# A change to a kernel

A Trainium2 kernel in Tile. Each change is traced through the code before it is run; then its result is given, and at the end why.

## The inputs

From the reference program:

~~~python
D_MODEL = 1024
BATCH = 1
SEQ = 256
DEPTH = 2
CHUNK = 64
N_MIXERS = 2
N_CONV_LAYERS = (DEPTH + 1) // 2
N_MLA_LAYERS = DEPTH // 2
D_FF = 2816
FFN_RES_WEIGHT = 0.5
CONV_WIDTH = 31
N_HEADS = 8
QK_NOPE = 128
QK_ROPE = 64
V_HEAD = 128
Q_LORA = 512
KV_LORA = 256
ROPE_THETA = 10000.0
Q_BLOCK = 128
RMS_EPS = 1e-6
POS_OFFSET_MAX = 65536
DEPTH_2 = 1
HEAD_DIM = 64
A_Q_HEADS = 8
A_KV_HEADS = 2
A_GROUP = A_Q_HEADS // A_KV_HEADS
WINDOW = 128
BLOCK = 128
B_HEADS = 4
B_VDIM = 2 * HEAD_DIM
A_WIDTH = A_Q_HEADS * HEAD_DIM
B_WIDTH = B_HEADS * B_VDIM
D_FF_2 = 256 * ((8 * D_MODEL // 3 + 255) // 256)
EPS = 1e-6
N_MOD = 9
NEG = -1e30
SPLIT_SIZES = (
    A_Q_HEADS * HEAD_DIM,
    A_KV_HEADS * HEAD_DIM,
    A_KV_HEADS * HEAD_DIM,
    B_HEADS * 2 * HEAD_DIM,
    B_HEADS * 2 * HEAD_DIM,
    B_HEADS * B_VDIM,
    D_MODEL,
    D_MODEL,
)
IN_COLS = sum(SPLIT_SIZES)
SPLIT_POINTS = tuple(int(v) for v in np.cumsum(SPLIT_SIZES)[:-1])
def setup_inputs(seed=0):
    out = dict(first_inputs(seed))
    for name, value in second_inputs(seed + 1).items():
        if name != "x":
            out[name + "_2"] = value
    return out
def setup_inputs(seed=0):
    import zlib
    import numpy as np
    out = dict(_drawn_inputs(seed))
    spreads = {}
    factors = {'ffn_norm1': 4.725,
     'mix_norm': 4.169,
     'ffn_norm2': 5.732,
     'conv_norm': 3.846,
     'mla_q_norm': 8.0,
     'mla_kv_norm': 8.0,
     'final_norm': 2.741,
     'b_mod_2': 3.325,
     'norm_ffn1_2': 8.0,
     'norm_mix_2': 8.0,
     'qn_a_2': 22.528,
     'kn_a_2': 22.292,
     'sink_a_2': 8.0,
     'qn_b_2': 8.0,
     'kn_b_2': 8.0,
     'lam_q1_2': 64.0,
     'lam_k1_2': 64.0,
     'lam_q2_2': 8.0,
     'lam_k2_2': 8.0,
     'subln_b_2': 64.0,
     'norm_ffn2_2': 24.612}
    for name, (base, spread) in spreads.items():
        noise = np.random.default_rng([zlib.crc32(name.encode()), seed]).standard_normal(out[name].shape)
        drawn = base * np.exp(spread * noise) if base else spread * noise
        out[name] = __import__('jax').numpy.asarray(drawn.astype(out[name].dtype))
    for name, factor in factors.items():
        out[name] = (out[name] * factor).astype(out[name].dtype)
    return out
~~~

## The kernel

This version passes the check below. Parts that the changes do not touch are left out, as marked.

~~~python
from contextlib import ExitStack, contextmanager
import numpy as np
import concourse.bass as bass
import concourse.tile as tile
from concourse import mybir
from concourse.masks import make_identity
from concourse._compat import with_exitstack
F32 = mybir.dt.float32
F32R = mybir.dt.float32r
BF16 = mybir.dt.bfloat16
I32 = mybir.dt.int32
AF = mybir.ActivationFunctionType
ALU = mybir.AluOpType
AX = mybir.AxisListType
PSUM = bass.MemoryType.PSUM
P = 128
S = 256
D = 1024
NF = 11
UN = 2048
KW = 31
EPS = 1e-6
LAM0 = 0.8 - 0.6 * 1.0
NEG = -1e30
R_RAW, R_HI, R_LO, R_W2 = 4, 16, 16, 8
class Build:
    def __init__(self, ctx, tc, a):
        self.tc, self.nc, self.a = tc, tc.nc, a
        pool = lambda name, **kw: ctx.enter_context(tc.tile_pool(name=name, bufs=1, **kw))
        self.sb = pool("sb")
        self.ps = pool("ps", space=PSUM)
        self.pinned = False
        self.last = None
        self.n = 0
        self.gtag = "wk"
        self.flip = 0
    def t(self, shape, dt=F32, tag=None, bufs=1, pool=None):
        self.n += 1
        return (pool or self.sb).tile(shape, dt, tag=tag, bufs=bufs, name=f"{tag}_{self.n}")
    def bank(self, shape=(P, 512), tag="wk", dt=F32):
        return self.t(list(shape), dt, tag=tag, bufs=4, pool=self.ps)
    def small(self, w=1):
        return self.t([P, w], tag=f"sm{w}", bufs=8)
    def raw(self, src, w=UN, step=UN):
        r = self.t([P, UN], tag="raw", bufs=R_RAW)
        for i in range(0, w, step):
            s = slice(i, min(i + step, w))
            self.nc.sync.dma_start(out=r[:, s], in_=src[:, s])
        return r
    def unit(self, src, n=512, pool=None):
        r = self.raw(src, 4 * n)
        return [self.piece(r, i, n, pool) for i in range(4)]
    def piece(self, r, i, n=512, pool=None):
        hi = self.t([P, 512], F32R, tag="whi", bufs=R_W2 if pool else R_HI, pool=pool)
        lo = self.t([P, 512], F32R, tag="wlo", bufs=R_W2 if pool else R_LO, pool=pool)
        u = hi[:, :n], lo[:, :n]
        self.split(*u, r[:, i * n : i * n + n])
        return u
    def split(self, hi, lo, src, scale=None):
        nc = self.nc
        if scale is None:
            i = nc.scalar.copy(hi, src)
            j = nc.vector.tensor_tensor(out=lo, in0=src, in1=hi.bitcast(F32), op=ALU.subtract)
        else:
            i = nc.scalar.mul(hi, src, scale)
            j = nc.vector.scalar_tensor_tensor(
                out=lo, in0=src, scalar=scale, in1=hi.bitcast(F32), op0=ALU.mult, op1=ALU.subtract
            )
        self.last = i, j
    @contextmanager
    def in_turn(self):
        with ExitStack() as s:
            for i in self.last:
                s.enter_context(self.tc.issue_after(i.ins))
            yield
    def pin(self, i):
        return self.tc.keep_in_program_order(i) if self.pinned else i
    def matmul(self, *args, **kw):
        return self.pin(self.nc.tensor.matmul(*args, **kw))
    def transpose(self, out, src, ident):
        return self.pin(self.nc.tensor.transpose(out, src, ident))
    def mm3(self, out, a, b, start, stop):
        mm = self.matmul
        mm(out, a[0], b[0], start=start, stop=False)
        mm(out, a[0], b[1], start=False, stop=False)
        mm(out, a[1], b[0], start=False, stop=stop)
    def bcast(self, src, w, tag, bufs=1, pool=None):
        t = self.t([P, w], tag=tag, bufs=bufs, pool=pool)
        self.nc.sync.dma_start(out=t, in_=src.partition_broadcast(P))
        return t
    def rsqrt_mean(self, ssq, n, w=1):
        v = self.small(w)
        self.nc.vector.tensor_scalar(
            out=v, in0=ssq, scalar1=1.0 / n, scalar2=EPS, op0=ALU.mult, op1=ALU.add
        )
        return self.pow_half(v, w)
    def pow_half(self, v, w=1):
        r = self.small(w)
        self.nc.gpsimd.tensor_tensor(
            out=r, in0=v, in1=self.mhalf[:, :1].to_broadcast([P, w]), op=ALU.pow
        )
        return r
    def sum_squares(self, src, n, scale=1.0):
        ssq = self.small()
        junk = self.t([P, 512], tag="junk").bitcast(BF16)
        self.nc.scalar.activation(junk[:, :n], src, AF.Square, scale=scale, accum_out=ssq)
        return ssq
    def rstd(self, src, n, scale=1.0):
        return self.rsqrt_mean(self.sum_squares(src, n, scale), n)
    def rstd_row(self, h):
        nc = self.nc
        a, b = (self.sum_squares(h[:, q * 512 : q * 512 + 512], 512) for q in range(2))
        v = self.small()
        nc.vector.tensor_scalar(
            out=v, in0=a, scalar1=1.0 / D, scalar2=EPS, op0=ALU.mult, op1=ALU.add
        )
        nc.vector.scalar_tensor_tensor(
            out=v, in0=b, scalar=1.0 / D, in1=v, op0=ALU.mult, op1=ALU.add
        )
        return self.pow_half(v)
    def transposed(self, src, nk, hi, lo):
        for k0 in range(0, nk, 4):
            m = min(4, nk - k0)
            pt = self.bank((P, 4, P))
            for k in range(m):
                self.transpose(
                    pt[:, k, :], src[:, (k0 + k) * P : (k0 + k + 1) * P], self.ident
                )
            self.split(hi[:, k0 : k0 + m, :], lo[:, k0 : k0 + m, :], pt[:, :m, :])
    def gained(self, src, x, gain, banks=2, tag="wk"):
        pt = [self.bank((P, 4, P), tag=tag) for _ in range(banks)]
        at = lambda k: pt[k % banks][:, k // banks, :]
        for k in range(8):
            self.transpose(at(k), src[:, k * P : k * P + P], self.ident)
        return [
            lambda k=k: self.split(x[0][:, k, :], x[1][:, k, :], at(k), gain[:, k : k + 1])
            for k in range(8)
        ]
    def xpair(self, t):
        return (
            self.t([P, 8, P], F32R, tag=f"xh{t}"),
            self.t([P, 8, P], F32R, tag=f"xl{t}"),
        )
    def turn_in(self, t, y, gain=None):
        def post():
            self.x[t] = x = self.xpair(t)
            if gain is None:
                return self.transposed(y, 8, *x)
            for split in self.gained(y, x, gain):
                split()
        return post
    def flush(self):
        for post in self.pending:
            post()
        self.pending = []
    def prep(self, t, gain):
        self.rs[t] = self.rstd_row(self.h[t])
        return self.turn_in(t, self.h[t], gain)
    def start(self, units, gain):
        nc, x = self.nc, self.a["x"]
        dma = nc.sync.dma_start
        raw, pieces = [], [[], []]
# ... lines 163 to 168 left out
        self.x = [self.xpair(t) for t in range(2)]
        def split(*steps):
            for f in steps:
                with self.in_turn() if self.last else ExitStack():
                    f()
        def piece(i):
            return lambda: pieces[i].append(self.piece(raw[i], len(pieces[i])))
# ... lines 176 to 181 left out
        ps = [self.cols(0, pieces, 512, ks=range(4))]
# ... lines 183 to 185 left out
        ps.append(self.cols(1, pieces, 512, ks=range(4)))
# ... lines 187 to 191 left out
    def warm_pe(self, n):
        ps = self.bank()
        for _ in range(n):
            self.matmul(ps, self.zeros[:, :P], self.zeros, start=True, stop=True)
    def scaled(self, y, src, scale):
        for q in range(2):
            s = slice(q * 512, q * 512 + 512)
            self.nc.vector.tensor_mul(y[:, s], src[:, s], scale[:, s])
    def shifted(self, y, r, shift):
        for q in range(2):
            s = slice(q * 512, q * 512 + 512)
            self.nc.vector.scalar_tensor_tensor(
                out=y[:, s], in0=y[:, s], scalar=r[:, :1], in1=shift[:, s],
                op0=ALU.mult, op1=ALU.add,
            )
    def prep_mod(self, t, scale, shift):
        y = self.t([P, D], tag="y", bufs=2)
        r = self.rstd_row(self.h[t])
        self.scaled(y, self.h[t], scale)
        self.shifted(y, r, shift)
        self.rs[t] = None
        return self.turn_in(t, y)
    def between(self, t, scale, shift):
        nc = self.nc
        y = self.t([P, D], tag="y", bufs=2)
# ... lines 217 to 235 left out
    def cols(self, t, units, n, ps=None, ks=range(8)):
        if ps is None:
            ps = self.bank(tag=self.gtag)
        for k in ks:
            a = tuple(x[:, k, :] for x in self.x[t])
            self.mm3(ps[:, :n], a, units[k // 4][k % 4], k == 0, k == 7)
        return ps
    def rows(self, acc, a, unit, start, stop):
        for nh in range(2):
            for kk in range(2):
                self.mm3(
                    acc[nh], tuple(x[:, kk, :] for x in a), unit[2 * kk + nh],
                    start and kk == 0, stop and kk == 1,
                )
    def ffn(self, w, finish, after, mid=None, slow=False, begun=None):
        nc, tc = self.nc, self.tc
        with tc.tile_pool(name=f"ffn{self.n}", bufs=1) as fp:
# ... lines 253 to 256 left out
            def up(j):
                u[j] = [self.unit(w[3 * j + i]) for i in range(2)]
            def down_in(j):
                w2[j] = self.unit(w[3 * j + 2], pool=fp)
            def load(j):
                up(j)
                down_in(j)
            def gate(j, t, ps):
                sc = 1.0 if self.rs[t] is None else self.rs[t][:, :1]
                sg = self.t([P, 256], tag="sg", bufs=2, pool=fp)
                nc.scalar.activation(sg, ps[:, :256], AF.Silu, scale=sc)
                g[j, t] = self.t([P, 256], tag="gg", bufs=3, pool=fp)
                nc.vector.scalar_tensor_tensor(
                    out=g[j, t], in0=ps[:, 256:], scalar=sc, in1=sg, op0=ALU.mult, op1=ALU.mult
                )
            def gu(j, t):
                gate(j, t, self.cols(t, u[j], 512))
            def turn(j, t):
                hi = self.t([P, 2, P], F32R, tag=f"gh{t}", bufs=2, pool=fp)
                lo = self.t([P, 2, P], F32R, tag=f"gl{t}", bufs=2, pool=fp)
                self.transposed(g[j, t], 2, hi, lo)
                g[j, t] = hi, lo
            def down(j, t):
                self.rows(acc[t], g[j, t], w2[j], j == 0, j == NF - 1)
# ... lines 281 to 334 left out
            if slow:
                post()
    def out_rows(self, x, units, finish, after, mid=None):
        acc, done, post = {}, [0, 0], []
        def step(order):
            for c in order:
                if c in "pm":
                    (post[0] if c == "p" else mid)()
                    continue
                t = int(c)
                if t not in acc:
                    acc[t] = [self.bank(tag="acc") for _ in range(2)]
                i = done[t]
                z = tuple(v[:, 2 * i : 2 * i + 2] for v in x[t])
                self.rows(acc[t], z, units[i], i == 0, i == 3)
                done[t] += 1
                if i == 3:
                    finish(t, acc[t])
                    (self.pending if t else post).append(after(t))
        return step
    def add_whole(self, t, acc):
        for nh in range(2):
            s = slice(nh * 512, nh * 512 + 512)
            self.nc.vector.tensor_add(self.h[t][:, s], acc[nh], self.h[t][:, s])
    def add_half(self, t, acc):
        for nh in range(2):
            s = slice(nh * 512, nh * 512 + 512)
            self.nc.vector.scalar_tensor_tensor(
                out=self.h[t][:, s], in0=acc[nh], scalar=0.5, in1=self.h[t][:, s],
                op0=ALU.mult, op1=ALU.add,
            )
    def setup(self):
        nc, a = self.nc, self.a
        self.h = [self.t([P, D], tag=f"h{t}") for t in range(2)]
        self.x, self.rs, self.pending = {}, {}, []
        self.zeros = self.t([P, 1024], BF16, tag="y", bufs=2)[:, :512]
        nc.vector.memset(self.zeros, 0.0)
        self.ident = self.t([P, P], tag="ident")
        make_identity(nc, self.ident)
        self.mhalf = self.t([P, 1], tag="mhalf")
        nc.gpsimd.memset(self.mhalf, -0.5)
        self.warm(AF.Silu)
        ones = self.t([P, P], tag="ones")
        nc.gpsimd.memset(ones, 1.0)
        self.ones = ones
        self.onesr = self.t([P, P], F32R, tag="onesr")
        nc.vector.tensor_copy(self.onesr, ones)
        self.identb = self.t([P, P], BF16, tag="identb")
        nc.vector.tensor_copy(self.identb, self.ident)
    def warm(self, func):
        w = self.small()
        self.nc.scalar.activation(w, self.mhalf, func)
    def gain(self, name):
        g = self.t([P, 8], tag="gcol", bufs=2)
        self.nc.sync.dma_start(out=g, in_=self.a[name])
        return g
    def copy(self, out, src):
        self.flip ^= 1
        if self.flip:
            self.nc.scalar.copy(out, src)
        else:
            self.nc.vector.tensor_copy(out, src)
    def rotary(self):
        nc, a = self.nc, self.a
        pos_i = self.t([P, 4], I32, tag="pos_i")
        for i, name in enumerate(("positions", "positions_2")):
            nc.sync.dma_start(
                out=pos_i[:, 2 * i : 2 * i + 2], in_=a[name][0].rearrange("(t p) -> p t", p=P)
            )
# ... lines 404 to 406 left out
        with self.tc.tile_pool(name="rot", bufs=1) as rp:
# ... lines 408 to 415 left out
            nc.vector.tensor_scalar(
                out=k, in0=ang, scalar1=0.15915494309189535, scalar2=big, op0=ALU.mult, op1=ALU.add
            )
            nc.vector.tensor_scalar(out=k, in0=k, scalar1=big, scalar2=None, op0=ALU.subtract)
            c1, c2 = 6.28125, 253.0 / 131072.0
            c3 = 6.283185307179586 - c1 - c2
            src = ang
            for c in (c1, c2, c3):
                nc.vector.scalar_tensor_tensor(
                    out=r, in0=k, scalar=-c, in1=src, op0=ALU.mult, op1=ALU.add
                )
                src = r
            lim = 3.1415925
            nc.vector.tensor_scalar(
                out=r, in0=r, scalar1=lim, scalar2=-lim, op0=ALU.min, op1=ALU.max
            )
            self.sin = self.t([P, 2, 2, 32], tag="sin")
            self.cos = self.t([P, 2, 2, 32], tag="cos")
            nc.scalar.activation(self.sin.rearrange("p a b c -> p (a b c)"), r, AF.Sin)
            nc.vector.scalar_tensor_tensor(
                out=k, in0=r, scalar=-1.0, in1=r, op0=ALU.mult, op1=ALU.max
            )
            nc.vector.tensor_scalar(
                out=k, in0=k, scalar1=-1.0, scalar2=1.5707963267948966, op0=ALU.mult, op1=ALU.add
            )
            nc.scalar.activation(self.cos.rearrange("p a b c -> p (a b c)"), k, AF.Sin)
    def conv(self, after):
        nc, tc, a = self.nc, self.tc, self.a
        with tc.tile_pool(name="conv", bufs=1) as cp:
            T = lambda shape, tag, dt=F32, bufs=1: self.t(shape, dt, tag=tag, bufs=bufs, pool=cp)
            wdw = T([P, 8, KW], "wdw")
            nc.sync.dma_start(out=wdw, in_=a["dw"])
            gch = T([P, 8], "gch")
            nc.sync.dma_start(out=gch, in_=a["conv_g"])
            pad = KW - 1
            ut = T([P, 8, pad + S], "ut")
            nc.gpsimd.memset(ut[:, :, :pad], 0.0)
            vt = T([P, 8, S], "vt")
            def taps_pe(c):
                ps = self.bank()
                for k in range(KW):
                    dg = T([P, P], "dg", bufs=4)
                    nc.scalar.activation(dg, self.ident, AF.Copy, scale=wdw[:, c, k : k + 1])
                    self.matmul(
                        ps[:, :S], dg, ut[:, c, k : k + S], start=k == 0, stop=k == KW - 1
                    )
                nc.scalar.copy(vt[:, c, :], ps[:, :S])
            def taps_dve(cs):
                for k in range(KW):
                    for c in cs:
                        v, src, w = vt[:, c, :], ut[:, c, k : k + S], wdw[:, c, k : k + 1]
                        if k == 0:
                            nc.scalar.activation(v, src, AF.Copy, scale=w)
                        else:
                            nc.vector.scalar_tensor_tensor(
                                out=v, in0=src, scalar=w, in1=v, op0=ALU.mult, op1=ALU.add
                            )
            us, un, half = {}, {}, {}
            def load(j):
                un[j] = [self.unit(a["pw1"][2 * j + i]) for i in range(2)]
            def glu(j, t):
                ps = self.cols(t, un[j], 512)
                if t not in half:
                    half[t] = self.small()
                    nc.vector.tensor_scalar(
                        out=half[t], in0=self.rs[t], scalar1=0.5, scalar2=None, op0=ALU.mult
                    )
                r = half[t][:, :1]
                sg = T([P, 256], "sg", bufs=2)
                nc.scalar.activation(sg, ps[:, 256:], AF.Tanh, scale=r)
                us[j, t] = T([P, 256], "u", bufs=4)
                nc.scalar.mul(us[j, t], ps[:, :256], r)
                nc.vector.scalar_tensor_tensor(
                    out=us[j, t], in0=sg, scalar=1.0, in1=us[j, t], op0=ALU.add, op1=ALU.mult
                )
            def turn(j, t):
                pt = self.bank((P, 4, P))
                for c in range(2):
                    self.transpose(pt[:, c, :], us[j, t][:, c * P : c * P + P], self.ident)
                nc.scalar.copy(
                    ut[:, 2 * j : 2 * j + 2, pad + t * P : pad + t * P + P], pt[:, :2, :]
                )
            load(0)
            load(1)
            glu(0, 0)
            glu(1, 0)
            self.flush()
            turn(0, 0)
            glu(0, 1)
            turn(1, 0)
            glu(1, 1)
            turn(0, 1)
            for j in (2, 3):
                load(j)
                glu(j, 0)
                turn(j - 1, 1)
                glu(j, 1)
                turn(j, 0)
            ssq = [self.bank(tag="acc") for _ in range(2)]
            ms = T([P, 2], "ms")
            squared = []
            def squares(c):
                sq = T([P, S], "sq", bufs=4)
                nc.scalar.activation(sq, vt[:, c, :], AF.Square)
                squared.append(c)
                for t in range(2):
                    self.matmul(
                        ssq[t][:, :1], sq[:, t * P : t * P + P], self.ones[:, :1],
                        start=len(squared) == 1, stop=len(squared) == 8,
                    )
            taps_pe(3)
            turn(3, 1)
            taps_pe(5)
            taps_dve((0, 1))
            for c in (0, 1, 3):
                squares(c)
            taps_pe(7)
            taps_dve((2, 4, 6))
            for c in (5, 2, 4, 6, 7):
                squares(c)
            uw = [self.unit(a["pw2"][0])]
            rb = T([P, S], "rb")
            prb = self.bank()
            for t in range(2):
                nc.vector.tensor_scalar(
                    out=ms[:, t : t + 1], in0=ssq[t][:, :1], scalar1=1.0 / D, scalar2=EPS,
                    op0=ALU.mult, op1=ALU.add,
                )
            r = self.pow_half(ms, 2)
            for t in range(2):
                rr = T([P, P], "rr", bufs=2)
                nc.vector.tensor_scalar(
                    out=rr, in0=self.ones, scalar1=r[:, t : t + 1], scalar2=None, op0=ALU.mult
                )
                self.matmul(
                    prb[:, t * P : t * P + P], rr, self.ident, start=True, stop=True
                )
            nc.vector.tensor_copy(rb, prb[:, :S])
            zh, zl = T([P, 8, S], "zh", F32R), T([P, 8, S], "zl", F32R)
            zs = [[z[:, :, t * P : t * P + P] for z in (zh, zl)] for t in range(2)]
            for c in range(8):
                z = T([P, S], "z", bufs=3)
                nc.vector.tensor_mul(z, vt[:, c, :], rb)
                nc.scalar.activation(z, z, AF.Silu, scale=gch[:, c : c + 1])
                self.split(zh[:, c, :], zl[:, c, :], z)
                if c == 1:
                    spread = self.last[1]
            with self.tc.issue_after(spread.ins):
                uw += [self.unit(a["pw2"][i]) for i in range(1, 4)]
            self.out_rows(zs, uw, self.add_whole, after)("0101001p1")
    def rope(self, out, x, cc, ss, heads, tmp):
        nc = self.nc
        v = lambda ap: ap.rearrange("p (h f d) -> p h f d", h=heads, f=2)
        bc = lambda tab, i: tab[:, i : i + 1, :].to_broadcast([P, heads, 32])
        for i in range(2):
            nc.vector.tensor_tensor(
                out=v(out)[:, :, i, :], in0=v(x)[:, :, i, :], in1=bc(cc, i), op=ALU.mult
            )
            nc.vector.tensor_tensor(
                out=v(tmp)[:, :, i, :], in0=v(x)[:, :, 1 - i, :], in1=bc(ss, i), op=ALU.mult
            )
        nc.vector.tensor_add(out, out, tmp)
    def to_heads(self, dst, src, t, m):
        pt = self.bank((P, 4, P))
        for i in range(m):
            self.transpose(pt[:, i, :], src[:, i * P : i * P + P], self.ident)
        self.copy(dst[:, :m, t * P : t * P + P], pt[:, :m, :])
    def mla(self, after):
        nc, tc, a = self.nc, self.tc, self.a
        mm = self.matmul
        scale = float((128 + 64) ** -0.5)
        with tc.tile_pool(name="mla", bufs=1) as mp:
            T = lambda shape, tag, dt=F32, bufs=1: self.t(shape, dt, tag=tag, bufs=bufs, pool=mp)
            gq = self.bcast(a["mla_q_norm"][0], 512, "gq", pool=mp)
            gkv = self.bcast(a["mla_kv_norm"][0], 256, "gkv", pool=mp)
            neg = T([1, 64], "neg", BF16)
            nc.gpsimd.memset(neg, NEG)
            early = T([1, P], "early", BF16)
            nc.gpsimd.memset(early[:, :64], 1.0)
            nc.gpsimd.memset(early[:, 64:], 0.0)
            ss = T([P, 2, 2, 32], "ss")
            cc = T([P, 2, 2, 32], "cc")
# ... lines 598 to 608 left out
            self.gtag = "acc"
            ua = [self.unit(a["wa"][i]) for i in range(2)]
            ub = [self.unit(a["wa"][2 + i], 320) for i in range(2)]
            uq = self.unit(a["wq_rope"][0])
            uv = self.unit(a["wkv"][1])
            def latent(t, src, g, n, dst):
                r = self.rs[t][:, :1]
                both = self.small()
                nc.vector.tensor_mul(both, self.rstd(src, n, scale=r), r)
                c = self.t([P, D], tag="y", bufs=2)
                nc.vector.scalar_tensor_tensor(
                    out=c[:, :n], in0=src, scalar=both[:, :1], in1=g, op0=ALU.mult, op1=ALU.mult
                )
                s = slice(t * P, t * P + P)
                return lambda: self.transposed(
                    c[:, :n], n // P, dst[0][:, :, s], dst[1][:, :, s]
                )
            def in_q(t):
                return latent(t, self.cols(t, ua, 512)[:, :512], gq, 512, cq)
            def in_kv(t):
                pb = self.cols(t, ub, 320)
                turn = latent(t, pb[:, :256], gkv, 256, ckv)
                kx = T([P, 64], "kx")
                nc.scalar.mul(kx, pb[:, 256:320], self.rs[t][:, :1])
# ... lines 633 to 636 left out
                def post():
                    turn()
                    self.to_heads(krt, kr, t, 1)
                return post
            def q_rope(t):
                ps = self.bank(tag="acc")
                for k in range(4):
                    self.mm3(
                        ps, tuple(x[:, k, t * P : t * P + P] for x in cq), uq[k], k == 0, k == 3
                    )
                qr = self.t([P, D], tag="y", bufs=2)[:, :512]
                tmp = self.t([P, 512], tag="junk")
                self.rope(qr, ps, cc[:, t], ss[:, t], 8, tmp)
                return lambda: self.to_heads(qrt, qr, t, 4)
            v = [T([P, D], f"v{t}") for t in range(2)]
            def values_in(t):
                for nh in range(2):
                    ps = self.bank(tag="acc")
                    for k in range(2):
                        self.mm3(
                            ps, tuple(x[:, k, t * P : t * P + P] for x in ckv),
                            uv[2 * k + nh], k == 0, k == 1,
                        )
                    self.copy(v[t][:, nh * 512 : nh * 512 + 512], ps)
            def head_t(dst, hd, piece, nk, x):
                ps = self.bank((P, 2, S), tag="acc")
                o = hd % 4 * P
                for k in range(nk):
                    self.mm3(
                        ps[:, 0, :], tuple(w[:, o : o + P] for w in piece(k)),
                        tuple(c[:, k, :] for c in x), k == 0, k == nk - 1,
                    )
                self.copy(dst[:, hd, :], ps[:, 0, :])
# ... lines 670 to 693 left out
            def query(hd):
                head_t(qnt, hd, lambda k: un[hd // 4][k], 4, cq)
            def softmax(hd):
# ... lines 697 to 731 left out
                pr[hd] = p
            def turn(hd):
                pt = self.bank((P, 4, P))
                for i in range(3):
                    self.transpose(pt[:, i, :], pr[hd][:, i * P : i * P + P], self.ident)
                pts[hd] = T([P, 3, P], "pT", bufs=2)
                self.copy(pts[hd], pt[:, :3, :])
            def values(hd):
                po = self.bank(tag="acc" if hd < 4 else "wk")
                hs = slice(hd * P, hd * P + P)
                mm(po[:, :S], v[0][:, hs], pts[hd][:, :2, :], start=True, stop=False)
                mm(po[:, P:S], v[1][:, hs], pts[hd][:, 2, :], start=False, stop=True)
                for t in range(2):
                    s = slice(t * P, t * P + P)
                    self.split(xs[t][0][:, hd, :], xs[t][1][:, hd, :], po[:, s])
# ... lines 747 to 771 left out
    def mod_setup(self, ctx):
        nc, a = self.nc, self.a
        c = self.t([P, 8], tag="c")
        nc.sync.dma_start(out=c, in_=a["c"])
        self.cact = self.t([P, 8], tag="cact")
        nc.scalar.activation(self.cact, c, AF.Silu)
        dram = ctx.enter_context(
            self.tc.tile_pool(name="mods", bufs=1, space=bass.MemoryType.DRAM)
        )
        self.mods = [dram.tile([1, 512], F32, name=f"mod{i}") for i in range(18)]
# ... lines 782 to 784 left out
        acc = self.t([P, 512], tag="macc", pool=self.fp)
# ... lines 786 to 801 left out
        ps = self.bank()
        self.matmul(ps, self.onesr, hi, start=True, stop=False)
        self.matmul(ps, self.onesr, lo, start=False, stop=True)
# ... lines 805 to 820 left out
    def mod_load(self, part, which):
        v = self.t([P, D], tag=("msh", "msc", "gain")[which], pool=(self.mp, self.mp, self.sb)[which])
        for half in range(2):
            self.nc.sync.dma_start(
                out=v[:, half * 512 : half * 512 + 512],
                in_=self.mods[6 * part + 2 * which + half][0].partition_broadcast(P),
            )
        return v
    def add_gated(self, t, acc, out=None):
        nc = self.nc
        for nh in range(2):
            s = slice(nh * 512, nh * 512 + 512)
            y = self.t([P, D], tag="y", bufs=2)[:, :512]
            nc.vector.tensor_mul(y, acc[nh], self.gate[:, s])
            nc.vector.tensor_add(self.h[t][:, s], self.h[t][:, s], y)
            if out is not None:
                nc.sync.dma_start(out=out[t * P : t * P + P, s], in_=self.h[t][:, s])
    def mix_setup(self):
        nc, a = self.nc, self.a
        T = lambda shape, tag, dt=F32, bufs=1: self.t(shape, dt, tag=tag, bufs=bufs, pool=self.mp)
# ... lines 841 to 880 left out
    def mix(self, after):
        nc, tc, a = self.nc, self.tc, self.a
        mm = self.matmul
        with tc.tile_pool(name="mix", bufs=1) as mp:
            T = lambda shape, tag, dt=F32, bufs=1: self.t(shape, dt, tag=tag, bufs=bufs, pool=mp)
# ... lines 886 to 907 left out
            def rotated(src, w, heads, name, t, dst):
                cc, ss = tabs[name]
                y = self.t([P, D], tag="y", bufs=2)
                self.rope(y[:, :w], src, cc[:, t], ss[:, t], heads, y[:, 512 : 512 + w])
                return lambda: self.to_heads(dst, y[:, :w], t, w // P)
            def normed_keys(src, w, heads, name, t, dst):
                r = inverse_rms(src, w, heads)
                xn = T([P, 2 * 2 * S], "pb", bufs=2)
                nc.vector.tensor_tensor(
                    out=xn[:, :w].rearrange("p (h d) -> p h d", h=heads),
                    in0=src.rearrange("p (h d) -> p h d", h=heads),
                    in1=r.unsqueeze(2).to_broadcast([P, heads, 64]), op=ALU.mult,
                )
                return rotated(xn[:, :w], w, heads, name, t, dst)
            def normed_queries(src, name, t, dst, rq):
                post = rotated(src, 512, 8, name, t, dst)
                nc.vector.tensor_copy(rq[:, t], inverse_rms(src, 512, 8, True))
                return post
# ... lines 926 to 930 left out
            def win(i, w=512):
                return [self.unit(a["win"][2 * i + k], w) for k in range(2)]
            units = {}
            def load(i, w=512):
                units[i] = win(i, w)
            rqa, rqb = (T([P, 2, 8], n) for n in ("rqa", "rqb"))
            def queries(i, name, dst, rq, t):
                return normed_queries(self.cols(t, units[i], 512), name, t, dst, rq)
            def keys_b(t):
                return normed_keys(self.cols(t, units[1], 512), 512, 8, "kn_b_2", t, kb)
            def values_b(t):
                self.copy(vb[t], self.cols(t, units[2], 512))
            def keys_a(t):
                ps = self.cols(t, units[4], 256)
                self.copy(va[t], ps[:, P : 2 * P])
                return normed_keys(ps[:, :P], P, 2, "kn_a_2", t, ka)
            sig = [T([P, 2 * D], f"sig{t}") for t in range(2)]
            def gates(i, t):
                ps = self.cols(t, units[5 + i], 512)
                nc.scalar.activation(sig[t][:, i * 512 : i * 512 + 512], ps, AF.Tanh, scale=0.5)
# ... lines 951 to 968 left out
            def exps(ps, nm, rq):
                p = T([P, 2, 2, S], "pb", bufs=2)
                sums = self.small(4)
                for i in range(2):
                    for t in range(2):
                        j = slice(2 * i + t, 2 * i + t + 1)
                        nc.scalar.activation(
                            p[:, i, t, :], ps[i][:, t, :], AF.Exp, bias=nm[:, j],
                            scale=rq[:, t, i : i + 1], accum_out=sums[:, j],
                        )
                return p, sums
            def by_head(mx):
                return mx.rearrange("p (i t) -> p i t", i=2)
            def turned(p):
                pt = self.bank((P, 2, 2, P))
                for t in range(2):
                    for kt in range(2):
                        self.transpose(
                            pt[:, kt, t, :], p[:, t, kt * P : kt * P + P], self.ident
                        )
                at = T([P, 2, 2, P], "pt", bufs=3)
                self.copy(at, pt)
                return at
# ... lines 992 to 1014 left out
            def turn_b(hd):
                pr["b", hd] = turned(pr["b", hd][:, 0])
            def out_b(hd):
                at = pr["b", hd]
                po = self.bank((P, 2, 2, P), tag="acc")
                for t in range(2):
                    for kt in range(2):
                        mm(po[:, 0, t, :], at[:, kt, t, :], vb[kt][:, hd * P : hd * P + P],
                           start=kt == 0, stop=kt == 1)
                self.copy(qb[:, hd].rearrange("p (t d) -> p t d", t=2), po[:, 0])
# ... lines 1025 to 1046 left out
            def turn_a(j):
                pr["a", j] = [turned(pr["a", j][:, i]) for i in range(2)]
            def out_a(j):
                po = self.bank(tag="acc")
                for i in range(2):
                    at = pr["a", j][i]
                    for kt in range(2):
                        mm(po[64 * i : 64 * i + 64, :S], va[kt][:, 64 * i : 64 * i + 64],
                           at[:, kt], start=kt == 0, stop=kt == 1)
                self.copy(qa[:, j], po[:, :S])
# ... lines 1057 to 1072 left out
            def branch(br, t, units):
                acc = [self.bank(tag="acc") for _ in range(2)]
                for i in range(2):
                    z = tuple(x[:, 4 * br + 2 * i : 4 * br + 2 * i + 2] for x in xs[t])
                    self.rows(acc, z, units[i], i == 0, i == 1)
                for nh in range(2):
                    s = slice(br * D + nh * 512, br * D + nh * 512 + 512)
                    nc.vector.scalar_tensor_tensor(
                        out=sig[t][:, s], in0=sig[t][:, s], scalar=1.0, in1=acc[nh],
                        op0=ALU.add, op1=ALU.mult,
                    )
            def branch_in(br):
                return [self.unit(a["wbr"][2 * br + i]) for i in range(2)]
            def split_a(t):
                self.split(xs[t][0][:, :4], xs[t][1][:, :4], qa[:, :, t * P : t * P + P])
            def merge(t):
                nc.vector.tensor_add(sig[t][:, :D], sig[t][:, :D], sig[t][:, D:])
                return lambda: self.transposed(sig[t][:, :D], 8, *m[t])
# ... lines 1091 to 1168 left out
            branch(0, 1, ubr[0])
            m[1] = self.xpair(1)
            mg1_turn = merge(1)
            self.gtag = "wk"
            self.out_rows(m, uw, self.add_gated, after, mg1_turn)("00m00111p1")
@with_exitstack
def tile_kernel(ctx, tc, a, out):
    b = Build(ctx, tc, a)
    nc = tc.nc
    b.setup()
    def then(gain):
        return lambda t: b.prep(t, gain)
    def mods(first, count, then=None):
        def mid(j):
            if j == 3 and then:
                then()
            if j % 2 == 0 and j // 2 <= count:
                b.mod_group(first + j // 2 - 1)
        return mid
    def modulated(part):
        shift, scale = b.mod_load(part, 0), b.mod_load(part, 1)
        return lambda t: b.prep_mod(t, scale, shift)
    g = b.gain("ffn_norm1_0")
    begun = b.start([a["f0"][i] for i in range(2)], g)
    with b.in_turn():
        b.mod_setup(ctx)
    g = b.gain("mix_norm_0")
    b.ffn(a["f0"], b.add_half, then(g), mods(0, 4, b.rotary), begun=begun)
    g = b.gain("ffn_norm2_0")
    b.conv(then(g))
    g = b.gain("ffn_norm1_1")
    b.ffn(a["f1"], b.add_half, then(g), mods(4, 4))
# ... lines 1201 to 1205 left out
    b.mp = ctx.enter_context(tc.tile_pool(name="mod", bufs=1))
    shift, scale = b.mod_load(0, 0), b.mod_load(0, 1)
    b.ffn(a["f3"], b.add_half, lambda t: b.between(t, scale, shift), mods(12, 3), slow=True)
    b.gate = b.mod_load(0, 2)
    b.mix_setup()
    b.ffn(a["f4"], b.add_gated, modulated(1), mods(15, 3), slow=True)
    b.gate = b.mod_load(1, 2)
    b.mix(modulated(2))
    b.gate = b.mod_load(2, 2)
    b.ffn(a["f5"], lambda t, acc: b.add_gated(t, acc, out[0]), lambda t: lambda: None)
def pack_gu(w1, w3):
    u = [w.reshape(2, 4, P, NF, 256) for w in (w1, w3)]
    return np.stack(u, axis=4).transpose(3, 0, 2, 1, 4, 5).reshape(NF, 2, P, UN)
def pack_rows(w):
    k = w.shape[0] // 256
    return w.reshape(k, 2, P, D).transpose(0, 2, 1, 3).reshape(k, P, UN)
def pack_cols(w, n=512):
    k, c = w.shape[0] // 512, w.shape[1] // n
    u = w.reshape(k, 4, P, c, n).transpose(3, 0, 2, 1, 4).reshape(c * k, P, 4 * n)
    return np.pad(u, ((0, 0), (0, 0), (0, UN - 4 * n)))
def pack_ffn(w1, w3, w2):
    return np.concatenate([pack_gu(w1, w3), pack_rows(w2)[:, None]], axis=1).reshape(
        3 * NF, P, UN
    )
def pack(i):
    o = {}
    for n in (
        "x", "positions", "positions_2", "mla_q_norm", "mla_kv_norm", "final_norm", "b_mod_2", "norm_ffn1_2", "norm_mix_2", "norm_ffn2_2",
        "qn_a_2", "kn_a_2", "qn_b_2", "kn_b_2", "lam_q1_2", "lam_k1_2", "lam_q2_2", "lam_k2_2",
        "subln_b_2",
    ):
        o[n] = np.asarray(i[n])
    i = {k: np.asarray(v) for k, v in i.items()}
    for n in ("ffn_norm1", "mix_norm", "ffn_norm2"):
        for l in range(2):
            o[f"{n}_{l}"] = i[n][l].reshape(8, P).T
    f = [(i[f"ffn{m}_w1"][l], i[f"ffn{m}_w3"][l], i[f"ffn{m}_w2"][l])
         for l in range(2) for m in (1, 2)]
    for m in (1, 2):
        w = i[f"w_ffn{m}_in_2"][0]
        f.append((w[:, : NF * 256], w[:, NF * 256 :], i[f"w_ffn{m}_out_2"][0]))
    for n, w in enumerate(f):
        o[f"f{n}"] = pack_ffn(*w)
    w = i["conv_w_pw1"][0].reshape(D, 2, 4, 256).transpose(0, 2, 1, 3).reshape(D, 2 * D)
    o["pw1"] = pack_cols(w)
    o["pw2"] = pack_rows(i["conv_w_pw2"][0])
    o["dw"] = i["conv_w_dw"][0].reshape(KW, 8, P).transpose(2, 1, 0)
    o["conv_g"] = i["conv_norm"][0].reshape(8, P).T
    w = i["mla_w_a"][0]
    o["wa"] = np.concatenate([pack_cols(w[:, :512]), pack_cols(w[:, 512:], 320)])
    w = i["mla_w_uq"][0]
    o["wq_nope"] = pack_cols(w[:, :, :128].reshape(512, D))
    o["wq_rope"] = pack_cols(w[:, :, 128:].reshape(512, 512))
    w = i["mla_w_ukv"][0]
    o["wkv"] = np.concatenate(
        [pack_rows(w[:, :, :128].reshape(256, D)), pack_rows(w[:, :, 128:].reshape(256, D))]
    )
    o["wo"] = pack_rows(i["mla_w_o"][0])
    o["c"] = i["c_2"][0].reshape(8, P).T
    w = i["w_mod_2"][0]
    o["wmod"] = pack_cols(w)
    w = i["w_in_2"][0]
    qa, ka, va, qb, kb, vb, ga, gb = np.split(w, [512, 640, 768, 1280, 1792, 2304, 3328], axis=1)
    qa = qa.reshape(D, 2, 4, 64).transpose(0, 2, 1, 3).reshape(D, 512)
    o["win"] = np.concatenate(
        [pack_cols(x) for x in (qb, kb, vb, qa)]
        + [pack_cols(np.concatenate([ka, va], axis=1), 256)]
        + [pack_cols(x) for x in (ga, gb)]
    )
    o["sink"] = i["sink_a_2"][0].reshape(2, 4).T.reshape(8).repeat(2)
    wa = i["w_branch_a_2"][0].reshape(2, 4, 64, D).transpose(1, 0, 2, 3).reshape(512, D)
    o["wbr"] = np.concatenate([pack_rows(wa), pack_rows(i["w_branch_b_2"][0])])
    o["wout"] = pack_rows(i["w_out_2"][0])
    o["inv_freq"] = (10000.0 ** (-np.arange(32) / 32.0)).astype(np.float32)
    return {k: np.ascontiguousarray(v) for k, v in o.items()}
def kernel(**inputs):
    import concourse.bacc as bacc
    from concourse.bass_utils import run_bass_kernel_spmd
    nc = bacc.Bacc("TRN2", target_bir_lowering=False, num_devices=1)
    arrays, a = {}, {}
    for name, value in pack(inputs).items():
        arrays[f"in_{name}_dram"] = value
        a[name] = nc.dram_tensor(
            f"in_{name}_dram", value.shape, mybir.dt.from_np(value.dtype), kind="ExternalInput"
        ).ap()
    out = nc.dram_tensor("out_0_dram", (1, S, D), F32, kind="ExternalOutput").ap()
    with tile.TileContext(nc) as tc:
        tile_kernel(tc, a, out)
    r = run_bass_kernel_spmd(nc, [arrays], core_ids=[0])
    return r.results[0]["out_0_dram"]
~~~

## The check

Each version is built for the chip and then run in the instruction-level simulator with its race detector on. The run must end, and the outputs must be finite and agree with the reference within bounds. A version can fail by a data race, a semaphore race, a deadlock, NaN or inf, wrong values, a read of memory that it has not written, or a refusal by the build. The simulator fills memory that was never written with NaN and refuses most reads of bytes that still belong to an earlier tile. Tile gives a tile its slot at its first write; tiles of one tag take their slots in the order in which the code first writes them, while other ready work may be reordered; a deadlock over slots is found when the kernel is built. The race detector takes semaphore waits and drains, with what follows from them, as order. Queue order serves between TensorE's matmuls and transposes, except in the row-tile case below; on another engine it does not order a compute instruction's write after an earlier compute instruction's read, whatever the distance. It also counts as data races, when nothing orders them, two engines on one PSUM bank and 32-partition quadrant, reads included; two matmuls from different row tiles of one tiling mode into one bank and quadrant; and two Pool instructions in which different Q7 cores both read or both write the same 16 partitions, the cores being counted from each operand's start partition. A wait on an engine's compute instruction covers its earlier compute instructions. Most reads of SBUF or PSUM bytes last written under another tensor's name are refused, padding included.

## Change 1, to the kernel above

~~~diff
--- before.py
+++ after.py
@@ -441,35 +441,73 @@
             nc.scalar.activation(self.cos.rearrange("p a b c -> p (a b c)"), k, AF.Sin)
     def conv(self, after):
         nc, tc, a = self.nc, self.tc, self.a
-        with tc.tile_pool(name="conv", bufs=1) as cp:
+        with ExitStack() as ctx:
+            cp = ctx.enter_context(tc.tile_pool(name="conv", bufs=1))
             T = lambda shape, tag, dt=F32, bufs=1: self.t(shape, dt, tag=tag, bufs=bufs, pool=cp)
-            wdw = T([P, 8, KW], "wdw")
-            nc.sync.dma_start(out=wdw, in_=a["dw"])
+            wdw = T([P, KW], "wdw")
+            nc.sync.dma_start(out=wdw, in_=a["dw0"])
             gch = T([P, 8], "gch")
             nc.sync.dma_start(out=gch, in_=a["conv_g"])
-            pad = KW - 1
-            ut = T([P, 8, pad + S], "ut")
-            nc.gpsimd.memset(ut[:, :, :pad], 0.0)
-            vt = T([P, 8, S], "vt")
-            def taps_pe(c):
+            ut = T([P, 8, KW + S], "ut")
+            nc.gpsimd.memset(ut[:, :, :KW], 0.0)
+            vt = [
+                self.t([P, D], tag="y", bufs=2).rearrange("p (c n) -> p c n", c=8)
+                for _ in range(2)
+            ]
+            v0 = T([P, S], "v0")
+            dram = ctx.enter_context(
+                tc.tile_pool(name="convd", bufs=1, space=bass.MemoryType.DRAM)
+            )
+            span = P + KW
+            dg, uq = {}, {}
+            def diagonals(c):
+                dg[c] = T([P, 8, 4, 32], f"dg{c}")
+                nc.sync.dma_start(
+                    out=dg[c].rearrange("p s j i -> p (s j i)"), in_=a["dg"][c - 1]
+                )
+            def ship(j, t):
+                d = dram.tile([2, P, span], F32, name=f"shift{j}{t}")
+                nc.sync.dma_start(
+                    out=d.rearrange("c p m -> p c m"),
+                    in_=ut[:, 2 * j : 2 * j + 2, t * P : t * P + span],
+                )
+                u = T([P, 8, span - 3], "shifted", bufs=3)
+                src = d.rearrange("c (g i) m -> i (c g) m", g=4)
+                for r in range(4):
+                    nc.sync.dma_start(
+                        out=u[32 * r : 32 * r + 32], in_=src[:, :, r : r + span - 3]
+                    )
+                uq[j, t] = u
+            def taps_pe(c, t):
                 ps = self.bank()
+                u = uq[c // 2, t]
+                for s in range(8):
+                    for g in range(4):
+                        self.matmul(
+                            ps[32 * g : 32 * g + 32, :P], dg[c][:, s, g, :],
+                            u[:, 4 * (c % 2) + g, 4 * s : 4 * s + P], start=s == 0, stop=s == 7,
+                        )
+                nc.vector.tensor_copy(vt[t][:, c, :], ps[:, :P])
+                squares(c, t, ps[:, :P])
+            def taps_dve():
                 for k in range(KW):
-                    dg = T([P, P], "dg", bufs=4)
-                    nc.scalar.activation(dg, self.ident, AF.Copy, scale=wdw[:, c, k : k + 1])
-                    self.matmul(
-                        ps[:, :S], dg, ut[:, c, k : k + S], start=k == 0, stop=k == KW - 1
-                    )
-                nc.scalar.copy(vt[:, c, :], ps[:, :S])
-            def taps_dve(cs):
-                for k in range(KW):
-                    for c in cs:
-                        v, src, w = vt[:, c, :], ut[:, c, k : k + S], wdw[:, c, k : k + 1]
-                        if k == 0:
-                            nc.scalar.activation(v, src, AF.Copy, scale=w)
-                        else:
-                            nc.vector.scalar_tensor_tensor(
-                                out=v, in0=src, scalar=w, in1=v, op0=ALU.mult, op1=ALU.add
-                            )
+                    src, w = ut[:, 0, k + 1 : k + 1 + S], wdw[:, k : k + 1]
+                    if k == 0:
+                        nc.scalar.activation(v0, src, AF.Copy, scale=w)
+                    else:
+                        nc.vector.scalar_tensor_tensor(
+                            out=v0, in0=src, scalar=w, in1=v0, op0=ALU.mult, op1=ALU.add
+                        )
+                for t in range(2):
+                    v = v0[:, t * P : t * P + P]
+                    nc.scalar.copy(vt[t][:, 0, :], v)
+            total = {}
+            def squares(c, t, src):
+                sq = T([P, P], f"sq{t}", bufs=3)
+                nc.scalar.activation(sq, src, AF.Square)
+                if t in total:
+                    nc.vector.tensor_add(sq, sq, total[t])
+                total[t] = sq
             us, un, half = {}, {}, {}
             def load(j):
                 un[j] = [self.unit(a["pw1"][2 * j + i]) for i in range(2)]
@@ -493,8 +531,10 @@
                 for c in range(2):
                     self.transpose(pt[:, c, :], us[j, t][:, c * P : c * P + P], self.ident)
                 nc.scalar.copy(
-                    ut[:, 2 * j : 2 * j + 2, pad + t * P : pad + t * P + P], pt[:, :2, :]
-                )
+                    ut[:, 2 * j : 2 * j + 2, KW + t * P : KW + t * P + P], pt[:, :2, :]
+                )
+                if t == 0:
+                    ship(j, 0)
             load(0)
             load(1)
             glu(0, 0)
@@ -505,64 +545,74 @@
             turn(1, 0)
             glu(1, 1)
             turn(0, 1)
-            for j in (2, 3):
-                load(j)
-                glu(j, 0)
-                turn(j - 1, 1)
-                glu(j, 1)
-                turn(j, 0)
-            ssq = [self.bank(tag="acc") for _ in range(2)]
-            ms = T([P, 2], "ms")
-            squared = []
-            def squares(c):
-                sq = T([P, S], "sq", bufs=4)
-                nc.scalar.activation(sq, vt[:, c, :], AF.Square)
-                squared.append(c)
-                for t in range(2):
-                    self.matmul(
-                        ssq[t][:, :1], sq[:, t * P : t * P + P], self.ones[:, :1],
-                        start=len(squared) == 1, stop=len(squared) == 8,
-                    )
-            taps_pe(3)
-            turn(3, 1)
-            taps_pe(5)
-            taps_dve((0, 1))
-            for c in (0, 1, 3):
-                squares(c)
-            taps_pe(7)
-            taps_dve((2, 4, 6))
-            for c in (5, 2, 4, 6, 7):
-                squares(c)
-            uw = [self.unit(a["pw2"][0])]
-            rb = T([P, S], "rb")
-            prb = self.bank()
-            for t in range(2):
-                nc.vector.tensor_scalar(
-                    out=ms[:, t : t + 1], in0=ssq[t][:, :1], scalar1=1.0 / D, scalar2=EPS,
-                    op0=ALU.mult, op1=ALU.add,
-                )
-            r = self.pow_half(ms, 2)
-            for t in range(2):
+            load(2)
+            glu(2, 0)
+            turn(1, 1)
+            for c in range(1, 8):
+                diagonals(c)
+            glu(2, 1)
+            taps_pe(1, 0)
+            turn(2, 0)
+            load(3)
+            glu(3, 0)
+            turn(2, 1)
+            taps_pe(2, 0)
+            taps_pe(3, 0)
+            turn(3, 0)
+            glu(3, 1)
+            ship(0, 1)
+            r, zs = {}, {}
+            def inverse(t):
+                ps = self.bank(tag="acc")
+                self.matmul(ps[:, :1], total[t], self.ones[:, :1], start=True, stop=True)
+                r[t] = self.rsqrt_mean(ps[:, :1], D)
+            def normed(t):
                 rr = T([P, P], "rr", bufs=2)
                 nc.vector.tensor_scalar(
-                    out=rr, in0=self.ones, scalar1=r[:, t : t + 1], scalar2=None, op0=ALU.mult
-                )
-                self.matmul(
-                    prb[:, t * P : t * P + P], rr, self.ident, start=True, stop=True
-                )
-            nc.vector.tensor_copy(rb, prb[:, :S])
-            zh, zl = T([P, 8, S], "zh", F32R), T([P, 8, S], "zl", F32R)
-            zs = [[z[:, :, t * P : t * P + P] for z in (zh, zl)] for t in range(2)]
-            for c in range(8):
-                z = T([P, S], "z", bufs=3)
-                nc.vector.tensor_mul(z, vt[:, c, :], rb)
-                nc.scalar.activation(z, z, AF.Silu, scale=gch[:, c : c + 1])
-                self.split(zh[:, c, :], zl[:, c, :], z)
-                if c == 1:
-                    spread = self.last[1]
-            with self.tc.issue_after(spread.ins):
-                uw += [self.unit(a["pw2"][i]) for i in range(1, 4)]
-            self.out_rows(zs, uw, self.add_whole, after)("0101001p1")
+                    out=rr, in0=self.ones, scalar1=r[t][:, :1], scalar2=None, op0=ALU.mult
+                )
+                prb = self.bank(tag="acc")[:, :P]
+                self.matmul(prb, rr, self.ident, start=True, stop=True)
+                zs[t] = self.xpair(t)
+                for c0, c1 in ((0, 2), (2, 4), (4, 8)):
+                    n = c1 - c0
+                    z = T([P, 4, P], "z", bufs=2)[:, :n]
+                    nc.vector.tensor_tensor(
+                        out=z, in0=vt[t][:, c0:c1, :],
+                        in1=prb.unsqueeze(1).to_broadcast([P, n, P]), op=ALU.mult,
+                    )
+                    for c in range(c0, c1):
+                        nc.scalar.activation(
+                            z[:, c - c0, :], z[:, c - c0, :], AF.Silu, scale=gch[:, c : c + 1]
+                        )
+                    self.split(zs[t][0][:, c0:c1, :], zs[t][1][:, c0:c1, :], z)
+            taps_pe(4, 0)
+            taps_pe(5, 0)
+            turn(3, 1)
+            ship(1, 1)
+            taps_dve()
+            uw = [self.unit(a["pw2"][i]) for i in range(2)]
+            taps_pe(6, 0)
+            taps_pe(7, 0)
+            ship(2, 1)
+            squares(0, 0, v0[:, :P])
+            taps_pe(1, 1)
+            ship(3, 1)
+            taps_pe(2, 1)
+            inverse(0)
+            taps_pe(3, 1)
+            taps_pe(4, 1)
+            normed(0)
+            uw += [self.unit(a["pw2"][i]) for i in range(2, 4)]
+            for c in range(5, 8):
+                taps_pe(c, 1)
+            squares(0, 1, v0[:, P:])
+            step = self.out_rows(zs, uw, self.add_whole, after)
+            step("0")
+            inverse(1)
+            step("0")
+            normed(1)
+            step("0011p11")
     def rope(self, out, x, cc, ss, heads, tmp):
         nc = self.nc
         v = lambda ap: ap.rearrange("p (h f d) -> p h f d", h=heads, f=2)
@@ -1249,7 +1299,13 @@
     w = i["conv_w_pw1"][0].reshape(D, 2, 4, 256).transpose(0, 2, 1, 3).reshape(D, 2 * D)
     o["pw1"] = pack_cols(w)
     o["pw2"] = pack_rows(i["conv_w_pw2"][0])
-    o["dw"] = i["conv_w_dw"][0].reshape(KW, 8, P).transpose(2, 1, 0)
+    w = i["conv_w_dw"][0]
+    o["dw0"] = w[:, :P].T
+    w = np.pad(w, ((1, 0), (0, 0))).reshape(8, 4, 8, 4, 32).transpose(2, 1, 4, 0, 3)[1:]
+    dg = np.zeros((7, 4, 32, 8, 4, 32), np.float32)
+    for k in range(32):
+        dg[:, :, k, :, :, k] = w[:, :, k]
+    o["dg"] = dg.reshape(7, P, 1024)
     o["conv_g"] = i["conv_norm"][0].reshape(8, P).T
     w = i["mla_w_a"][0]
     o["wa"] = np.concatenate([pack_cols(w[:, :512]), pack_cols(w[:, 512:], 320)])
~~~

### Trace

1. Hunks in order.
 - `conv` head: `wdw` shrinks to [P, 31] from `a["dw0"]`. `ut` grows to 8 x 287. `vt` becomes two "y" tiles. New: `v0`, DRAM pool "convd", `diagonals` (tags dg1..dg7), `ship` (tag "shifted", bufs 3), and a `taps_pe(c, t)` with 32-column matmuls. `taps_dve` handles channel block 0 only, and `squares` uses tags sq0/sq1, bufs 3.
 - `turn`: destination offset becomes KW, and `ship(j, 0)` follows each t = 0 turn.
 - Schedule: new order, `inverse`, `normed`, `zs` in the xh/xl tags, `out_rows` called in four pieces.
 - `pack`: "dw" is replaced by "dw0" and "dg".

2. Tap alignment. The old code read `ut[:, c, k : k + S]` with 30 zeros in front, so tap k of output n is x[n+k-30]. With 31 zeros that value sits at column n+k+1. `taps_dve` reads `ut[:, 0, k + 1 : k + 1 + S]`; at k = 30 it ends at 287, the tile's width. For the PE path, `src[:, :, r : r + span - 3]` gives u[32r+i, ., m] = ut[tP+m+r], and the matmul reads m = 4s+n, hence column tP+n+4s+r. Tap index k+1 = 4s+r, and `np.pad(w, ((1, 0), (0, 0)))` puts w[k] at row k+1 with row 0 zero. Both agree.

3. Do the packed diagonals match? Padded w is (32, 1024), reshaped (s, r, c, g, i), transposed to (c, r, i, s, g), block 0 dropped. `dg[:, :, k, :, :, k] = w[:, :, k]` has shape (7, 4, 8, 4) on both sides. Row 32r+i, free (s, g, j) agrees with `T([P, 8, 4, 32])`. Output partition 32g+j sums over (r, i) with only i = j nonzero: channel 128c+32g+j. `a["dg"][c - 1]` accounts for the dropped block.

4. Bounds in `ship`. span = 159. t = 0 reads columns 0..158: pad 0..30 from the memset and 31..158 from `turn(j, 0)`. t = 1 reads 128..286, written by both turns. The t = 1 ships follow their turns: `ship(0, 1)` after `turn(0, 1)`, `ship(1, 1)` after `turn(1, 1)`, `ship(2, 1)` after `turn(2, 1)`, `ship(3, 1)` after `turn(3, 1)`. Slice r = 3 ends at 159; matmul s = 7 ends at 28+128 = 156, u's last dimension. Four DMAs of 32 partitions fill all 128 rows of u, so no unwritten byte is read. The grouping `(c g)` has strides 128·span = 4·(32·span), so it merges into one step; partitions come from dim 0 alone on the SBUF side.

5. Is the DRAM write ordered before the four reads? The skill on DMA says two DMAs on one queue are unordered without a completion wait. `d` is a pool tile, so its accesses are tracked and a wait is generated, as the mods tiles in DRAM are written and later read by `partition_broadcast`. Names `shift{j}{t}` differ for all eight tiles.

6. PSUM in `taps_pe`. For s = 0 the four matmuls with `start=True` write partitions 0-31, 32-63, 64-95, 96-127 of one bank. The skill's PSUM page makes the zero region the bank times the quadrants written, so these four open groups do not clear each other. Each contracts all 128 rows, so there is one row tile and four column tiles; column tiles may share a bank on disjoint partitions. The start at 96 is a column position that the TensorE page of the skill lists. Vector copies `ps[:, :P]` and Scalar squares the same bank: a same-tensor pair of two engines, which Tile serialises. Both read only after the s = 7 matmuls.

7. Slots of "shifted" (3), in write order: (0,0), (1,0), (2,0), (3,0), (0,1), (1,1), (2,1), (3,1).
 - The fourth needs (0,0) released: `taps_pe(1, 0)` is earlier.
 - The fifth needs (1,0): `taps_pe(2, 0)`, `taps_pe(3, 0)` are earlier.
 - The sixth needs (2,0): `taps_pe(4, 0)`, `(5, 0)` are earlier.
 - The seventh needs (3,0): `taps_pe(6, 0)`, `(7, 0)` are earlier.
 - The eighth needs (0,1): `taps_pe(1, 1)` is earlier.
 No wait points forward. The diagonals load before the first `taps_pe`, each under its own tag.

8. Other tags. "whi"/"wlo" have 16 slots: loads 0 and 1 fill them; `load(2)` needs un[0], last read in `glu(0, 1)`; `load(3)` needs un[1], read in `glu(1, 1)`; the first two pw2 units need un[2], read in `glu(2, 1)`; the last two need un[3], read in `glu(3, 1)`. All precede. "u" (4): the fifth, `glu(2, 0)`, follows `turn(0, 0)`; the eighth, `glu(3, 1)`, follows `turn(1, 1)`. sq0 and sq1 form a chain where only the previous total is held, so three slots suffice. "acc": inverse(0), prb, two for out rows 0, then inverse(1) and its prb reuse the first two, and out rows 1 takes slots released by them. The sequential order satisfies every one.

9. Tag "y": vt[0] and vt[1] hold both slots to the end of `normed`. Does conv need a third? `then(g)` calls `prep`, which transposes h and creates no "y". `self.zeros` is an older "y" tile; its known reader is `warm_pe`, whose callers are left out. A read of it after conv would keep a slot from vt[1]. The mla latents also write several "y" tiles, so zeros must be free by then; callers between conv and there are not printed.

10. xh/xl reuse: `zs[t] = self.xpair(t)` is first written in `normed`, after `glu(3, t)`, the last reader of self.x[t]. `self.x[t]` still names the old pair, but nothing prints a read of it before the post replaces it. After "0", "0", "00", row tile 0 has done = 4, `finish` runs and the post is queued; then "11", "p" runs it, and its new pair waits for matmuls already issued. Row 1 goes to pending, flushed in the next ffn as before. `zs[1]` exists before the first "1".

11. Norm values. `total[0]` at `inverse(0)` contains c = 1..7 and `squares(0, 0, ...)`; `total[1]` likewise. The ones matmul sums channels per time, `rsqrt_mean` divides by D. rr.T @ ident gives r[n] in every row. `in1=prb.unsqueeze(1).to_broadcast` is the only PSUM input of that Vector instruction; Pool's `pow` reads SBUF smalls. All eight vt blocks of a t are written before its `normed`, block 0 by `nc.scalar.copy`. The z tile is read only in the written `[:, :n]`.

12. Space, in bytes per partition. Conv now: dg 7 x 4096 = 28672, shifted 3 x 4992 = 14976, ut 9184, u 4096, z 4096, sq 3072, sg 2048, v0 1024, rr 1024, wdw 124, gch 32: 68348, before about 52200. The printed tags of "sb": raw 32768, whi and wlo 65536, x 16384, h 8192, y 8192, junk 2048, gain 4096, constants 1792, sin/cos 1024, smalls below 1000: about 141000. The sum is about 209300 of about 208 KiB. That leaves about 3.5 KiB, but tags in the left-out lines (`start`, `between`, `tile_kernel`) cannot be added, so this stays open without showing an overflow.

13. Weighing. No printed line gives a race, forward wait, unwritten read or wrong index. The riskiest new access is the DRAM round trip of `ship` into u, closed by the tile tracking on `d` and by the bounds 159 and 156. The residual risks are the SBUF total, a possible refusal there, and the zeros tile's hidden readers. The forecast is that the version passes.

Verdict before the run: it passes the check (chance of passing: 77 in 100).

### Result

The version passed the check. It also gave the right result on a Trainium2 chip.

## Why change 1 passed

A near version deadlocked:

~~~text
DeadlockException: Deadlock detected!
Tile whi_769_3480 (needed by I-3482, InstTensorCopy from kernel.py::62) is waiting for a slot of tag 'whi' of pool 'sb' (bufs=16); all of that tag's slots are held by whi_662_2730, whi_664_2734, whi_666_2738, whi_668_2742, whi_671_2748, whi_673_2752, whi_675_2756, whi_677_2760, whi_709_3133, whi_711_3137, whi_713_3141, whi_715_3145, whi_718_3151, whi_720_3155, whi_722_3159, whi_724_3163.
Tile shifted_654_2598 (needed by I-2599, InstDMACopy from kernel.py::474) is waiting for a slot of tag 'shifted' of pool 'conv' (bufs=3); all of that tag's slots are held by shifted_591_2332, shifted_621_2427, shifted_649_2553.
[cut]
~~~

From that version to this one (the hunks that bear on the fault; 2 others are left out):

~~~diff
--- before.py
+++ after.py
@@ -532,5 +534,6 @@
                     ut[:, 2 * j : 2 * j + 2, KW + t * P : KW + t * P + P], pt[:, :2, :]
                 )
-                ship(j, t)
+                if t == 0:
+                    ship(j, 0)
             load(0)
             load(1)
@@ -543,13 +546,20 @@
             glu(1, 1)
             turn(0, 1)
-            for j in (2, 3):
-                load(j)
-                glu(j, 0)
-                if j == 2:
-                    for c in range(1, 8):
-                        diagonals(c)
-                turn(j - 1, 1)
-                glu(j, 1)
-                turn(j, 0)
+            load(2)
+            glu(2, 0)
+            turn(1, 1)
+            for c in range(1, 8):
+                diagonals(c)
+            glu(2, 1)
+            taps_pe(1, 0)
+            turn(2, 0)
+            load(3)
+            glu(3, 0)
+            turn(2, 1)
+            taps_pe(2, 0)
+            taps_pe(3, 0)
+            turn(3, 0)
+            glu(3, 1)
+            ship(0, 1)
             r, zs = {}, {}
             def inverse(t):
@@ -577,13 +587,16 @@
                         )
                     self.split(zs[t][0][:, c0:c1, :], zs[t][1][:, c0:c1, :], z)
-            taps_pe(1, 0)
-            taps_pe(2, 0)
+            taps_pe(4, 0)
+            taps_pe(5, 0)
             turn(3, 1)
+            ship(1, 1)
             taps_dve()
             uw = [self.unit(a["pw2"][i]) for i in range(2)]
-            for c in range(3, 8):
-                taps_pe(c, 0)
+            taps_pe(6, 0)
+            taps_pe(7, 0)
+            ship(2, 1)
             squares(0, 0, v0[:, :P])
             taps_pe(1, 1)
+            ship(3, 1)
             taps_pe(2, 1)
             inverse(0)
~~~

What broke in the near version: the three "shifted" slots. They are first written in the order of the ship calls, and a slot returns only after the taps that read it.

The near version shipped inside every turn, all (j, 1) tiles included, giving the order (0,0), (1,0), (0,1), (1,1), (2,0), (2,1), (3,0), (3,1). Counting tile names, shifted_654 is (3,0). Its holders 591, 621 and 649 are (0,1), (1,1) and (2,1). Their readers begin with `taps_pe(1, 1)`, which stands after `taps_pe(6, 0)` and `taps_pe(7, 0)`, and those read (3,0). Banks of tag "wk" are first written in code order, so `taps_pe(1, 1)` cannot overtake them; the printed part of the message does not show that wait, but the rule of the stated check gives it.

The whi line follows: 662 to 677 and 709 to 724 are the four `uw` units, held until the stalled output rows run.

This version adds `if t == 0:` before `ship(j, 0)`, so all four t = 0 tiles go first. It places `taps_pe(1, 0)` before `turn(2, 0)` and `taps_pe(3, 0)` before `ship(0, 1)`, and puts each later ship after the taps that free its slot. The deciding rule, first writes of one tag in code order, comes from the stated check; the held slots come from the message.

The trace in hindsight. Step 7 decided it: all five reuses recount correctly, and each freeing `taps_pe` precedes its ship. Step 8 correctly clears "whi". One false detail, in step 1: "`out_rows` called in four pieces". It is called once, and the returned `step` is called three times: "0", "0", "0011p11". Step 12's totals recount: 68348 for conv, about 209300 in all. Step 9 (zeros) and step 12 (space) rested on left-out lines; the pass settles that the build found room and that no hidden reader blocked the "y" slots. Step 5 argued DRAM ordering by analogy with the mods tiles; the clean run and the right result on the chip support it.

To carry over. When a staging tile with few slots is filled in one order and consumed in another, list its fills in code order and check that the last reader of the slot each one reuses comes before any work that waits for that fill.
